# A change to a kernel

A Trainium2 kernel in Tile. Each change is traced through the code before it is run; then its result is given, and at the end why.

## The inputs

From the reference program:

~~~python
D_MODEL = 1024
BATCH = 1
SEQ = 256
DEPTH = 2
HEAD_DIM = 64
ATTN_BLOCK = 128
DIL_PATTERNS = ((128, 1), (512, 4), (2048, 16))
N_DIL = 3
DIL_HEADS = 6
CONV_WIDTH = 384
CONV_K = 3
NSA_Q_HEADS = 6
NSA_KV_HEADS = 2
NSA_GROUP = NSA_Q_HEADS // NSA_KV_HEADS
CMP_BLOCK = 32
CMP_STRIDE = 16
CMP_HIDDEN = 128
SEL_BLOCK = 64
N_SEL = 16
NSA_WINDOW = 512
N_NSA_BRANCH = 3
SWA_Q_HEADS = 6
SWA_KV_HEADS = 2
SWA_GROUP = SWA_Q_HEADS // SWA_KV_HEADS
SWA_WINDOW = 128
BRANCH_WIDTH = 384
N_BRANCH = 4
D_FF = 2816
N_EXPERTS = 8
TOP_K = 2
D_FF_EXPERT = 3584
PLE_DIM = 256
LN_EPS = 1e-5
ALPHA = (2 * DEPTH) ** 0.25
BETA = (8 * DEPTH) ** -0.25
NEG_INF = -1e30
DIL_WIDTH = N_DIL * DIL_HEADS * HEAD_DIM
NSA_KV_WIDTH = NSA_KV_HEADS * HEAD_DIM
SWA_KV_WIDTH = SWA_KV_HEADS * HEAD_DIM
N_IN = sum(COLUMN_SIZES)
kernel_name = 'hybrid_dilated_conv_nsa_swa_moe_deepnorm'
~~~

The reference program's inputs, by name, type and shape:

~~~text
x: float32 [1, 256, 1024]
p: float32 [2, 1, 256, 256]
w_in: float32 [2, 1024, 6418]
conv_w: float32 [2, 3, 384]
cmp_pos: float32 [2, 2, 32, 64]
cmp_w1: float32 [2, 2, 2048, 128]
cmp_b1: float32 [2, 2, 128]
cmp_w2: float32 [2, 2, 128, 64]
cmp_b2: float32 [2, 2, 64]
sinks: float32 [2, 6]
w_branch: float32 [2, 4, 384, 1024]
w_merge_gate: float32 [2, 4, 1024, 1024]
b_merge_gate: float32 [2, 4, 1024]
w_out: float32 [2, 1024, 1024]
ln_mix_g: float32 [2, 1024]
ln_mix_b: float32 [2, 1024]
ffn_w_gate: float32 [1, 1024, 2816]
ffn_w_up: float32 [1, 1024, 2816]
ffn_w_down: float32 [1, 2816, 1024]
w_router: float32 [1, 1024, 8]
b_router: float32 [1, 8]
moe_w_gate: float32 [1, 8, 1024, 3584]
moe_w_up: float32 [1, 8, 1024, 3584]
moe_w_down: float32 [1, 8, 3584, 1024]
ple_w: float32 [2, 256, 1024]
ple_gate_w: float32 [2, 1024, 1024]
ple_gate_b: float32 [2, 1024]
ln_ffn_g: float32 [2, 1024]
ln_ffn_b: float32 [2, 1024]
~~~

## The kernel

This version passes the check below. Parts that the changes do not touch are left out, as marked.

~~~python
from contextlib import ExitStack
import concourse.bass as bass
import concourse.tile as tile
from concourse import mybir
from concourse.masks import make_identity
F32 = mybir.dt.float32
F32R = mybir.dt.float32r
BF16 = mybir.dt.bfloat16
I32 = mybir.dt.int32
AF = mybir.ActivationFunctionType
ALU = mybir.AluOpType
AX = mybir.AxisListType
PSUM = bass.MemoryType.PSUM
P = 128
S = 256
NT = S // P
D = 1024
KD = D // P
DEPTH = 2
NF = 2816 // P
NE = 8
NBIG = 2
HP = P // 2
FE = 3584
NFB = FE // 512
NVC = 260
NV = 6 * NVC
WCOL = 4 * NVC
ALPHA = (2 * DEPTH) ** 0.25
EPS = 1e-5
BIG = 1e30
GELU_C = 0.7978845608028654
PP_CONV, PP_POS, PP_B1, PP_B2K, PP_BM, PP_N = 0, 9, 41, 43, 44, 76
Z_CMP, Z_QC, Z_KD, Z_CONV = 18, 22, 25, 29
RW_GM, RW_BM, RW_GF, RW_BF, RW_PB, RW_V2, RW_SK, RW_N = 0, 1024, 2048, 3072, 4096, 5120, 5184, 5190
def build(ctx, tc, d):
    nc = tc.nc
    v, sc, te, gp = nc.vector, nc.scalar, nc.tensor, nc.gpsimd
    sb = ctx.enter_context(tc.tile_pool(name="sb", bufs=1))
    dram = ctx.enter_context(tc.tile_pool(name="dram", bufs=1, space=bass.MemoryType.DRAM))
    NRAW, NWS, NGT, NZA = 3, 4, 16, 16
    def stile(shape, dt, tag, bufs=1, pool=sb):
        return pool.tile(shape, dt, tag=tag, name=tag, bufs=bufs)
# ... lines 44 to 50 left out
    def raw_half():
        if not spare:
            pair = stile([P, 2, WCOL], F32, "raw", NRAW)
            spare.extend((pair[:, 0], pair[:, 1]))
        return spare.pop(0)
    def raw_pair():
        spare.clear()
        return stile([P, 2, WCOL], F32, "raw", NRAW).rearrange("p a n -> p (a n)")
    def load(src, cols):
        raw = raw_half()
        nc.sync.dma_start(raw[:, :cols], src)
        return raw
    def split_into(hi, lo, src):
        return sc.copy(hi, src), v.tensor_tensor(lo, src, hi.bitcast(F32), ALU.subtract)
    def wsplit(src, cols):
        raw = load(src, cols)
        hi = stile([P, WCOL], F32R, "wh", NWS)
        lo = stile([P, WCOL], F32R, "wl", NWS)
        split_into(hi[:, :cols], lo[:, :cols], raw[:, :cols])
        return hi, lo
    def mm3(*jobs):
        late = []
        for ps, (ah, al), (bh, bl), asl, bsl, first, last, stream in jobs:
            te.matmul(ps, ah[asl], bh[bsl], start=first, stop=False)
            if stream == "a":
                te.matmul(ps, ah[asl], bl[bsl], start=False, stop=False)
                late.append((ps, al[asl], bh[bsl], last))
            else:
                te.matmul(ps, al[asl], bh[bsl], start=False, stop=False)
                late.append((ps, ah[asl], bl[bsl], last))
        for ps, lhs, rhs, last in late:
            te.matmul(ps, lhs, rhs, start=False, stop=last)
    def cs(c0, n):
        return (slice(None), slice(c0, c0 + n))
    def tok_proj(pss, n, wsrc, act, lag, keep=0):
        ws, kept = {}, []
        for k0 in range(n + lag):
            for t in range(NT):
                k = k0 - t * lag
                if not 0 <= k < n:
                    continue
                if k not in ws:
                    ws[k] = wsplit(wsrc(k), 1024)
                def step(k=k, t=t):
                    a, sl = act(k, t)
                    mm3(*[(pss[t][:, c * 512:(c + 1) * 512], a, ws[k], sl, cs(c * 512, 512), k == 0, k == n - 1, "b")
                          for c in range(2)])
                if t == NT - 1 and k >= n - keep:
                    kept.append(step)
                else:
                    step()
        return kept
    def feature_jobs(ps, w):
        return [(ps[:, :S], w, (xt_h, xt_l), cs(k * P, P), (slice(None), slice(None), k), k == 0, k == KD - 1, "a")
                for k in range(KD)]
    def rows_tile(i, off, n, tag="row", bufs=2):
        t = stile([P, n], F32, tag, bufs)
        nc.sync.dma_start(t, d["rows"][i:i + 1, off:off + n].broadcast_to([P, n]))
        return t
    xt_h = stile([P, NT, KD, P], F32R, "xth")
    xt_l = stile([P, NT, KD, P], F32R, "xtl")
# ... lines 112 to 128 left out
    def to_xt(bank, x, t):
        def half(q):
            ps = bank()
            for c in range(4):
                k = 4 * q + c
                te.transpose(ps[:, c * P:(c + 1) * P], x[:, k * P:(k + 1) * P], ident)
            split_into(xt_h[:, t, 4 * q:4 * q + 4, :], xt_l[:, t, 4 * q:4 * q + 4, :],
                       ps.rearrange("p (c n) -> p c n", c=4))
        return half
    with tc.tile_pool(name="psa", bufs=1, space=PSUM) as pa:
        def mm_ps():
            return pa.tile([P, 512], F32, tag="mm", name="mm", bufs=3)
        def po_ps():
            return pa.tile([P, 512], F32, tag="po", name="po", bufs=1)
        def sc_ps():
            return pa.tile([P, 1024], F32, tag="sc", name="sc", bufs=2)
        raw = raw_half()
        w0 = tuple(stile([P, WCOL], F32R, n, NWS) for n in ("wh", "wl"))
        for q in range(2):
            xr = stile([P, 4, S], F32, "x", 4)
            for a in range(0, 4, 2):
# ... lines 150 to 152 left out
                nc.sync.dma_start(raw[c], d["wz"][0, 0][c])
                split_into(*(z.rearrange("p t k n -> p k t n")[:, k:k + 2] for z in (xt_h, xt_l)),
                           xr[:, a:a + 2, :].rearrange("p k (t n) -> p k t n", t=NT))
                split_into(w0[0][c], w0[1][c], raw[c])
        pw_dram = dram.tile([NT, 2, P, 512], F32, name="pw_dram", tag="pw_dram")
        for i in range(DEPTH):
            with tc.tile_pool(name=f"mix{i}", bufs=1) as mp:
                def zmm(f):
                    w = w0 if i + f == 0 else wsplit(d["wz"][i, f], 1024)
                    ps = mm_ps()
                    mm3(*feature_jobs(ps, w))
                    return ps
                def ztile(f, scale=None, tag="za", bufs=NZA, off=0, width=S):
                    ps = zmm(f)
                    z = stile([P, width], F32, tag, bufs, mp)
                    if scale is None:
                        v.tensor_copy(z[:, off:off + S], ps[:, :S])
                    else:
                        sc.mul(z[:, off:off + S], ps[:, :S], scale)
                    return z
                NSC = -0.125
                za = {}
                def z_a(j):
                    for g in range(3):
                        za["q", g, j] = ztile(6 * j + 2 * g, NSC)
                        za["k", g, j] = ztile(6 * j + 2 * g + 1)
                vt = stile([P, NT, NV], F32, "vt", 1, mp)
                def z_v():
                    for c in range(6):
                        pst = [mm_ps() for _ in range(NT)]
                        w = [wsplit(d["wv"][i, 2 * c + half], WCOL) for half in range(2)]
                        for t in range(NT):
                            for half in range(2):
                                mm3(*[(pst[t][:, :NVC], (xt_h, xt_l), w[half],
                                       (slice(None), t, 4 * half + kk),
                                       cs(kk * NVC, NVC), half + kk == 0, half == 1 and kk == 3, "b")
                                      for kk in range(4)])
                        for t in range(NT):
                            (sc.copy if t else v.tensor_copy)(vt[:, t, c * NVC:(c + 1) * NVC], pst[t][:, :NVC])
                def branch_out(ps, hi, lo, scale):
                    sc.mul(hi, ps, scale)
                    v.scalar_tensor_tensor(lo, ps, scale, hi.bitcast(F32), ALU.mult, ALU.subtract)
                def new_branch():
                    return [(stile([P, S], F32R, "brh", 12, mp), stile([P, S], F32R, "brl", 12, mp)) for _ in range(3)]
                def soft_tile():
                    return stile([P, 3 * S], F32, "ms", 2, mp)
                def pt_tile():
                    return stile([P, 3 * S], F32, "pt", 2, mp)
                def sm(n):
                    return stile([P, n], F32, f"sm{n}", 6, mp)
                def softmax_rows(pe, st, spans):
                    n = len(spans)
                    for b, (o, w) in enumerate(spans):
                        sc.activation(pe[:, o:o + w], pe[:, o:o + w], AF.Exp, bias=st[:, b:b + 1], scale=-1.0,
                                      accum_out=st[:, n + b:n + b + 1])
                    v.reciprocal(st[:, 2 * n:3 * n], st[:, n:2 * n])
                def scale_rows(pe, f, spans):
                    for b, (o, w) in enumerate(spans):
                        v.tensor_scalar(pe[:, o:o + w], pe[:, o:o + w], f[:, b:b + 1], None, ALU.mult)
                def transposed(pe, nb):
                    pst = sc_ps()
                    for b in range(nb):
                        te.transpose(pst[:, b * P:(b + 1) * P], pe[:, b * P:(b + 1) * P], ident)
                    return pst
                def half(s):
                    return slice(64 * s, 64 * s + 64)
                def together(products, behind=False):
                    for n, (out, lhs, rhs, first, last) in enumerate(products):
                        ins = te.matmul(out, lhs, rhs, start=first, stop=last)
                        if n or behind:
                            tc.keep_in_program_order(ins)
                def pv(po, t, blocks):
                    todo = [blocks(s) for s in range(2)]
                    together([(po[half(s), t * P:(t + 1) * P], *todo[s][n], n == 0, n == len(todo[s]) - 1)
                              for n in range(len(todo[0])) for s in (1, 0)])
                def attn_a(j, br):
                    po = po_ps()
                    for t in range(NT):
                        nk = (t + 1) * P
                        n = 3 * nk
                        mask = (ma0 if t == 0 else ma1).rearrange("p g n -> p (g n)")
                        groups = ((0, 1),) if t == 0 else ((0,), (1,))
                        tiles = [sc_ps() for _ in groups]
                        pss = [tiles[0][:, 512 * s:] if t == 0 else tiles[s] for s in range(2)]
                        together([(pss[s][:, g * nk:(g + 1) * nk], za["q", g, j][half(s), t * P:(t + 1) * P],
                                   za["k", g, j][half(s), :nk], True, True) for g in range(3) for s in range(2)], t > 0)
                        where = {}
                        for heads in groups:
# ... lines 241 to 249 left out
                            pst = transposed(pe, 3 * nh * (t + 1))
                            pt = pt_tile()
                            sc.copy(pt[:, :nh * n], pst[:, :nh * n])
                            for b, s in enumerate(heads):
                                where[s] = pt[:, b * n:b * n + n]
                        def blocks(s):
                            return [(vt[:, kb, (g * 6 + 2 * j + s) * 64:(g * 6 + 2 * j + s) * 64 + 64],
                                     where[s][:, g * nk + kb * P:g * nk + (kb + 1) * P])
                                    for g in range(3) for kb in range(t + 1)]
                        pv(po, t, blocks)
                    branch_out(po[:, :S], br[j][0], br[j][1], 0.5)
                def attn_d(br, zq, zk):
                    for j in range(3):
                        po = po_ps()
                        tiles = [sc_ps() for _ in range(NT)]
                        together([(tiles[t][:, 512 * s:512 * s + (t + 1) * P], zq[j][half(s), t * P:(t + 1) * P],
                                   zk[half(s), :(t + 1) * P], True, True) for t in range(NT) for s in range(2)], j > 0)
                        pe = soft_tile()
                        st = sm(12)
                        es = sm(4)
                        spans = [(0, P), (P, P), (2 * P, S), (2 * P + S, S)]
                        for b, (o, w) in enumerate(spans):
                            t, s = divmod(b, 2)
                            h = 3 * s + j
                            v.tensor_tensor_reduce(pe[:, o:o + w], tiles[t][:, 512 * s:512 * s + w],
                                                   ma0[:, 0, :] if t == 0 else md1, 1.0, nsk[:, h:h + 1], ALU.add,
                                                   ALU.min, st[:, b:b + 1])
                            sc.activation(pe[:, o:o + w], pe[:, o:o + w], AF.Exp, bias=st[:, b:b + 1], scale=-1.0,
# ... lines 278 to 285 left out
                        pst = transposed(pe, 6)
                        pt = pt_tile()
                        sc.copy(pt, pst[:, :3 * S])
                        for t in range(NT):
                            pv(po, t, lambda s: [
                                (vt[:, kb, 1408 + s * 64:1408 + s * 64 + 64],
                                 pt[:, spans[2 * t + s][0] + kb * P:spans[2 * t + s][0] + (kb + 1) * P])
                                for kb in range(t + 1)])
                        branch_out(po[:, :S], br[j][0], br[j][1], 0.5)
                def compress():
                    gall = stile([P, 2, 16, 2, 16], F32, "row", 2)
                    gs = [gall[:, kv] for kv in range(2)]
                    for kv in range(2):
# ... lines 299 to 301 left out
                        for hd in range(2):
                            r = slice(64 * hd, 64 * hd + 64)
                            v.tensor_copy(f[0:64, hd, 0:256], ps[r, 0:256])
                            sc.copy(f[64:128, hd, 0:255], ps[r, 1:256])
# ... lines 306 to 323 left out
                    for kv in range(2):
                        c = slice(kv * 32, kv * 32 + 32)
                        v.tensor_scalar(hx[:, c], ps[:, kv * 64:kv * 64 + 32], pp[:, PP_B1 + kv:PP_B1 + kv + 1], None,
                                        ALU.add)
# ... lines 328 to 348 left out
                def nsa_gates():
                    gt = stile([P, NT, 3, 6], F32, "gtok", 1, mp)
                    flat = gt.rearrange("p t b h -> p t (b h)")
                    sc.activation(flat, vt[:, :, 1536:1554], AF.Tanh, scale=0.5)
                    v.tensor_scalar(flat, flat, 1.0, None, ALU.add)
                    v.tensor_scalar(gt[:, 0, 0, :], gt[:, 0, 0, :], vis, None, ALU.mult)
                    return gt
                def attn_c(br, zq, zs, zw, vc, gt):
# ... lines 357 to 359 left out
                    for j in range(3):
                        po = po_ps()
                        for t in range(NT):
                            nk = (t + 1) * P
                            mask = ma0[:, 0, :] if t == 0 else mc1
                            groups = ((0, 1),) if t == 0 else ((0,), (1,))
                            tiles = [sc_ps() for _ in groups]
                            pss = [tiles[0][:, 512 * s:] if t == 0 else tiles[s] for s in range(2)]
                            wo = 16 + nk if t == 0 else 512
                            together([(pss[s][:, o:o + w], zq[j][half(s), t * P:(t + 1) * P], z[half(s), :w], True, True)
                                      for z, o, w in ((zw, wo, nk), (zs, 0, 16 + nk)) for s in range(2)],
                                     j + t > 0)
                            where = {}
                            pc = pcs[(j + t) % 2]
                            for heads in groups:
# ... lines 375 to 399 left out
                                for b, s in enumerate(heads):
                                    te.transpose(pst[:, 512 + b * P:512 + (b + 1) * P], pc[:, s], ident)
                                pt = pt_tile()
                                sc.copy(pt[:, :512 + nh * P], pst[:, :512 + nh * P])
                                for b, s in enumerate(heads):
                                    where[s] = (pt[:, 2 * nk * b:2 * nk * (b + 1)], pt[:, 512 + b * P:512 + (b + 1) * P])
                            def blocks(s):
                                return [(vt[:, kb, 1152 + br_i * 128 + s * 64:1152 + br_i * 128 + s * 64 + 64],
                                         where[s][0][:, br_i * nk + kb * P:br_i * nk + (kb + 1) * P])
                                        for br_i in range(2) for kb in range(t + 1)] + [(vc[:, s], where[s][1])]
# ... lines 410 to 427 left out
                def gates(m):
                    gs = []
                    for j in range(KD):
                        w = wsplit(d["wmg"][i, m, j], 1024)
                        ps = mm_ps()
                        mm3(*feature_jobs(ps, w))
                        g = stile([P, S], F32, "gt", NGT, mp)
                        sc.activation(g, ps[:, :S], AF.Tanh, bias=bmh[:, m * 8 + j:m * 8 + j + 1], scale=0.5)
                        gs.append(g)
                    return gs
                def merge(m, br, gs, first, last):
                    for jp in range(4):
                        w = wsplit(d["wbr"][i, m, jp], 768)
                        for j2 in range(2):
                            j = 2 * jp + j2
                            ps = mm_ps()
                            mm3(*[(ps[:, :S], w, br[k], cs((j2 * 3 + k) * P, P), cs(0, S), k == 0, k == 2, "a")
                                  for k in range(3)])
                            dst = merged[j] if first else gs[j]
                            v.scalar_tensor_tensor(dst, gs[j], 1.0, ps[:, :S], ALU.add, ALU.mult)
                            if not first:
                                gp.tensor_tensor(merged[j], merged[j], gs[j], ALU.add)
                            if last:
                                hi = stile([P, S], F32R, "za", NZA, mp)
                                lo = stile([P, S], F32R, "za", NZA, mp)
                                split_into(hi, lo, merged[j])
                                m_split[j] = (hi, lo)
                br_a, br_b = new_branch(), new_branch()
# ... lines 456 to 466 left out
                def keep(ap, n, base, step, cm, fill=BIG):
                    gp.affine_select(ap, ap, pattern=[[step, n]], compare_op=ALU.is_ge, fill=fill, base=base,
                                     channel_multiplier=cm)
# ... lines 470 to 532 left out
                praw = stile([P, 2, S], F32, "ms", 2, mp)
                nc.sync.dma_start(praw, d["pt"][i])
                wp = stile([P, 3, WCOL], F32R, "vt", 1, mp)
                pe_h, pe_l = [], []
# ... lines 537 to 553 left out
                                        ALU.subtract)
                pso = [sc_ps() for _ in range(NT)]
                tok_proj(pso, KD, lambda k: d["wo"][i, k], lambda k, t: (m_split[k], cs(t * P, P)), 2)
                for t in range(NT):
                    for c in range(2):
                        ps = mm_ps()
                        ts, cc = cs(t * P, P), slice(c * 512, c * 512 + 512)
                        for k in range(2):
                            te.matmul(ps, pe_h[k][ts], wp[:, k, cc], start=(k == 0), stop=False)
                            te.matmul(ps, pe_l[k][ts], wp[:, k, cc], start=False, stop=False)
                        te.matmul(ps, pe_h[0][ts], wp[:, 2, cc], start=False, stop=False)
                        for n in range(2):
                            te.matmul(ps[:, n * S:(n + 1) * S], pe_h[1][ts], wl1[2 * c + n], start=False, stop=(n == 1))
                        for n in range(2):
                            o = stile([P, S], F32, "gt", NGT, mp)
                            sc.copy(o, ps[:, n * S:(n + 1) * S])
                            sc.dma_start(pw_dram[t, c][:, n * S:(n + 1) * S], o)
            with tc.tile_pool(name=f"chan{i}", bufs=1) as mp:
                x_new = []
                for t in range(NT):
                    xn = stile([P, D], F32, "x", 4)
                    def fill(c):
                        cc = cs(c * 512, 512)
                        v.scalar_tensor_tensor(xn[cc], x_tok[t][cc], ALPHA, pso[t][cc], ALU.mult, ALU.add)
                    layer_norm(xn, *rows, fill, to_xt(po_ps if t else mm_ps, xn, t))
                    x_new.append(xn)
                x_tok = x_new
                if i % 2 == 1:
                    route = moe_route(tc, d, stile, mm_ps, x_tok, xt_h, xt_l, split_into, mm3, ident, ones_bf)
                    moe_start, moe_run = moe(tc, d, mp, stile, route, split_into, raw_pair, (NRAW, NWS), ident)
                    moe_start(mm_ps)
                psg = [sc_ps() for _ in range(NT)]
                kept = tok_proj(psg, KD, lambda k: d["wpg"][i, k],
                                lambda k, t: ((xt_h, xt_l), (slice(None), t, k)), 2, 4 if i % 2 else 0)
                res, pb = [], []
                def embed(t):
                    if t == 0:
                        pb.append(rows_tile(i, RW_PB, D))
                    pw = [stile([P, 512], F32, "hl" if c else "hh", 2, mp) for c in range(2)]
                    for c in range(2):
                        nc.sync.dma_start(pw[c], pw_dram[t, c])
                    u = stile([P, D], F32, "x", 4)
                    v.tensor_tensor(u, psg[t], pb[0], ALU.add)
                    sc.activation(u, u, AF.Tanh, scale=0.5)
                    for c in range(2):
                        cc = cs(c * 512, 512)
                        v.scalar_tensor_tensor(u[cc], u[cc], 1.0, pw[c], ALU.add, ALU.mult)
                    if i % 2 == 0:
                        v.scalar_tensor_tensor(u, x_tok[t], ALPHA, u, ALU.mult, ALU.add)
                    res.append(u)
                for t in range(NT):
                    if kept:
                        kept.append(lambda t=t: embed(t))
                    else:
                        embed(t)
                if i % 2 == 0:
                    j = i // 2
                    psd = [sc_ps() for _ in range(NT)]
                    LAG = 4
                    def gate_up(f):
                        pair = []
                        for nm in ("fg", "fu"):
                            w = wsplit(d[nm][j, f], 1024)
                            ps = mm_ps()
                            mm3(*feature_jobs(ps, w))
                            pair.append(ps)
                        hs = stile([P, S], F32, "hs", 2, mp)
                        sc.activation(hs, pair[0][:, :S], AF.Silu)
                        v.tensor_tensor(hs, hs, pair[1][:, :S], ALU.mult)
                        hi = stile([P, S], F32R, "fh", LAG + 3, mp)
                        lo = stile([P, S], F32R, "fl", LAG + 3, mp)
                        split_into(hi, lo, hs)
                        return hi, lo
                    hs, wd = {}, {}
                    def down(f, t):
                        if not 0 <= f < NF:
                            return
                        if t == 0:
                            raw = load(d["fd"][j, f], 1024)
                            wd[f] = [stile([P, D], F32R, n, LAG + 2, mp) for n in ("dh", "dl")]
                            split_into(*wd[f], raw[:, :D])
                        mm3(*[(psd[t][:, c * 512:(c + 1) * 512], hs[f], wd[f], cs(t * P, P), cs(c * 512, 512),
                               f == 0, f == NF - 1, "b") for c in range(2)])
# ... lines 637 to 644 left out
                    for t in range(NT):
                        xn = res[t]
                        def fill(c):
                            cc = cs(c * 512, 512)
                            v.tensor_tensor(xn[cc], xn[cc], psd[t][cc], ALU.add)
                        layer_norm(xn, *rows, fill, to_xt(po_ps if t else mm_ps, xn, t))
                        x_new.append(xn)
                    x_tok = x_new
                else:
                    rows = []
                    moe_run((mm_ps, po_ps, sc_ps), kept, res, lambda:
                            rows.extend(rows_tile(i, o, D) for o in (RW_GF, RW_BF)), lambda t: v.scalar_tensor_tensor(res[t], x_tok[t], ALPHA, res[t], ALU.mult, ALU.add))
                    for t in range(NT):
                        xn = res[t]
                        layer_norm(xn, *rows, lambda c: None, lambda c: nc.sync.dma_start(
                            d["out"][t * P:(t + 1) * P, c * 512:(c + 1) * 512], xn[:, c * 512:(c + 1) * 512]))
def moe_route(tc, d, stile, mm_ps, x_tok, xt_h, xt_l, split_into, mm3, ident, ones_bf):
    nc = tc.nc
    v, sc, te, gp = nc.vector, nc.scalar, nc.tensor, nc.gpsimd
# ... lines 664 to 666 left out
    slots = [stile([P, P], F32, f"slots{n}") for n in range(2)]
    gp.iota(slots[0], pattern=[[1, P]], base=0, channel_multiplier=0, allow_small_or_imprecise_dtypes=True)
    gp.iota(slots[1].rearrange("p (h n) -> p h n", h=2), pattern=[[0, 2], [1, HP]], base=0, channel_multiplier=0,
            allow_small_or_imprecise_dtypes=True)
    wr = stile([P, KD * NE], F32, "wr")
# ... lines 672 to 675 left out
    wrl = stile([P, KD * NE], F32R, "wrl")
    split_into(wrh, wrl, wr)
    ps = mm_ps()
    mm3(*[(ps[:NE, :S], (wrh, wrl), (xt_h, xt_l), (slice(None), slice(k * NE, k * NE + NE)), (slice(None), slice(None), k),
           k == 0, k == KD - 1, "a") for k in range(KD)])
    lt = stile([NE, S], F32, "lt")
    v.tensor_scalar(lt, ps[:NE, :S], br, None, ALU.add)
    ps = mm_ps()
# ... lines 684 to 720 left out
    ps = mm_ps()
# ... lines 722 to 742 left out
    v.tensor_reduce(pos, hot, AX.X, ALU.add)
    over = stile([P, NE], F32, "over")
    cap = stile([P, NE], F32, "cap")
    v.tensor_scalar(cap, pos, float(NBIG), float(P - HP), ALU.is_lt, ALU.mult)
    v.tensor_scalar(cap, cap, float(HP), None, ALU.add)
    v.tensor_tensor(over, cnt, cap, ALU.subtract)
    most = stile([P, 1], F32, "cmax")
    v.tensor_reduce(most, over, AX.X, ALU.max)
    v.tensor_scalar(most, most, 0.0, None, ALU.max)
    cmi = stile([P, 1], I32, "cmi")
    v.tensor_copy(cmi, most)
    hot = stile(sq, F32, "hot")
    v.tensor_tensor(hot, pos.unsqueeze(1).broadcast_to(sq), eidx.unsqueeze(2).broadcast_to(sq), ALU.is_equal)
    prod = stile(sq, F32, "hprod", 2)
    v.tensor_tensor(prod, hot, eidx.unsqueeze(1).broadcast_to(sq), ALU.mult)
    order = stile([P, NE], F32, "order")
    v.tensor_reduce(order, prod, AX.X, ALU.add)
    orderi = stile([P, NE], I32, "orderi")
    v.tensor_copy(orderi, order)
    srank = stile(sh, F32, "srank")
    scomb = stile(sh, F32, "scomb")
    for dst, src in ((srank, rank), (scomb, comb)):
        for t in range(NT):
            prod = stile(sq, F32, "hprod", 2)
            v.tensor_tensor(prod, hot, src[:, t].unsqueeze(1).broadcast_to(sq), ALU.mult)
            v.tensor_reduce(dst[:, t], prod, AX.X, ALU.add)
    return dict(comb=comb, rank=rank, cap=cap, cmi=cmi, x=x_tok, slots=slots, idx=idx, order=orderi, srank=srank,
                scomb=scomb)
def moe(tc, d, mp, stile, r, split_into, raw_pair, bufs, ident):
    nc = tc.nc
    v, sc, te, gp = nc.vector, nc.scalar, nc.tensor, nc.gpsimd
    slots, x = r["slots"], r["x"]
    NRAW, NWS = bufs
    NMR = 8
    count = [0]
    def pair(src):
        n = count[0]
        count[0] += 1
        raw = stile([P, 2 * D], F32, "mraw", NMR, mp) if n % (NMR + NRAW) < NMR else raw_pair()[:, :2 * D]
        nc.sync.dma_start(raw, src)
        return raw[:, :D], raw[:, D:]
    def wsplit(raw):
        hi, lo = (stile([P, WCOL], F32R, x, NWS) for x in ("wh", "wl"))
        last[:] = split_into(hi[:, :D], lo[:, :D], raw)
        return hi, lo
    last = []
    def cols(c0, n):
        return (slice(None), slice(c0, c0 + n))
    mm, tr = te.matmul, te.transpose
    def mm3(jobs):
        late = []
        for ps, (ah, al), (bh, bl), asl, bsl, first, last_ in jobs:
            mm(ps, ah[asl], bh[bsl], start=first, stop=False)
            mm(ps, al[asl], bh[bsl], start=False, stop=False)
            late.append((ps, ah[asl], bl[bsl], last_))
        for ps, lhs, rhs, last_ in late:
            mm(ps, lhs, rhs, start=False, stop=last_)
    class Big:
        def __init__(self, bank, src, rk, wcol):
            self.src, self.wcol, self.bank = src, wcol, bank
            self.pm = stile([P, NT, P], F32, "pm", 2, mp)
            for t in range(NT):
                v.tensor_scalar(self.pm[:, t], slots[0], rk(t), None, ALU.is_equal)
            self.eh, self.el = (stile([P, KD, P], F32R, x) for x in ("xth", "xtl"))
            self.steps = [lambda q=q: self.gather(q) for q in range(4)] + [self.scatter_matrix]
        def gather(self, q):
            ps = self.bank()
            for k in range(2 * q, 2 * q + 2):
                for t in range(NT):
                    mm(ps[cols((k % 2) * P, P)], x[t][cols(k * P, P)], self.pm[:, t], start=(t == 0), stop=(t == NT - 1))
            split_into(self.eh[:, 2 * q:2 * q + 2], self.el[:, 2 * q:2 * q + 2],
                       ps[:, :2 * P].rearrange("p (c n) -> p c n", c=2))
        def scatter_matrix(self):
            self.pt = stile([P, S], F32R, "pt", 2, mp)
            ps = self.bank()
            for t in range(NT):
                tr(ps[cols(t * P, P)], self.pm[:, t], ident)
            sc.copy(self.pt, ps[:, :S])
        def gate_up(self, pb, f, between):
            pg, pu = pb.gu(), pb.gu()
            for kk in range(4):
                for raw, ps in zip(pair(self.src("mgu", f * 4 + kk)), (pg, pu)):
                    w = wsplit(raw)
                    mm3([(ps, (self.eh, self.el), w, (slice(None), 2 * kk + a), cols(a * 512, 512),
                          kk + a == 0, kk == 3 and a == 1) for a in range(2)])
                    between()
            return pg, pu
        def activate(self, gu, behind_split=True):
            pg, pu = gu
            h = stile([P, 512], F32, "h", 2, mp)
            with ExitStack() as behind:
                if last and behind_split:
                    behind.enter_context(tc.issue_after(last[0].ins))
                    behind.enter_context(tc.issue_after(last[1].ins))
                sc.activation(h, pg, AF.Silu)
                v.tensor_tensor(h, h, pu, ALU.mult)
            return h
        def transposed(self, ps, h):
            for a in range(4):
                tr(ps[cols(a * P, P)], h[cols(a * P, P)], ident)
            hh = stile([P, 512], F32R, "hh", 2, mp)
            hl = stile([P, 512], F32R, "hl", 2, mp)
            split_into(hh, hl, ps)
            return hh, hl
        def new_dn(self, pb):
            self.dn = pb.dn
        def down(self, ht, f, between=None):
            for a in range(4):
                if between is not None and a == 2:
                    between()
                n = 4 * f + a
                if a % 2 == 0:
                    raw = pair(self.src("md", n // 2))
                w = wsplit(raw[a % 2])
                mm3([(self.dn[c], ht, w, cols(a * P, P), cols(c * 512, 512), n == 0, n == 4 * NFB - 1)
                     for c in range(2)])
        def finish(self, ax, acc):
            ys = [stile([P, 2, 512], F32R, "ys", 2, mp) for _ in range(2)]
            def half(c):
                split_into(ys[c][:, 0], ys[c][:, 1], self.dn[c])
            def scatter(c, t):
                cc = cols(c * 512, 512)
                ps = ax()
                for part in range(2):
                    mm(ps, self.pt[cols(t * P, P)], ys[c][:, part], start=(part == 0), stop=(part == 1))
                v.scalar_tensor_tensor(acc[t][cc], ps, self.wcol(t), acc[t][cc], ALU.mult, ALU.add)
            return [lambda c=c: half(c) for c in range(2)] + \
                [lambda c=c, t=t: scatter(c, t) for c in range(2) for t in range(NT)]
    hidden = [stile([P, 512], F32, f"hsm{n}", 1, mp) for n in range(2)]
    scatters = [stile([P, 2, S], F32, f"pts{n}", 1, mp) for n in range(2)]
    made_small = [0]
    class Small:
        def __init__(self, bank, src, rk, wcol):
            self.src, self.wcol, self.bank = src, wcol, bank
            self.pm = stile([P, NT, P], F32, "pm", 2, mp)
            for t in range(NT):
                v.tensor_scalar(self.pm[:, t], slots[1], rk(t), None, ALU.is_equal)
            self.xe = stile([P, KD, HP], F32, "xes", 2, mp)
            self.turn = 0
            self.pt = scatters[made_small[0] % 2]
            made_small[0] += 1
            self.steps = [lambda q=q: self.gather(q) for q in range(2)] + [self.scatter_matrix]
        def gather(self, q):
            ps = self.bank()
            for k in range(4 * q, 4 * q + 4):
                for t in range(NT):
                    mm(ps[cols((k % 4) * HP, HP)], x[t][cols(k * P, P)], self.pm[:, t, :HP], start=(t == 0),
                              stop=(t == NT - 1))
            sc.copy(self.xe[:, 4 * q:4 * q + 4], ps[:, :4 * HP].rearrange("p (c n) -> p c n", c=4))
        def scatter_matrix(self):
            ps = self.bank()
            for t in range(NT):
                tr(ps[cols(t * P, P)], self.pm[:, t], ident)
            for c in range(2):
                half = slice(HP * c, HP * c + HP)
                sc.copy(self.pt[half, c], ps[half, :S])
        def gate_up(self, pb, f, between):
            ps = pb.gu()
            for kk in range(4):
                w = pair(self.src("mgu", f * 4 + kk))[::-1]
                for a in range(2):
                    k = 2 * kk + a
                    for s in range(2):
                        mm(ps[HP * s:HP * s + HP], self.xe[:, k], w[s][cols(a * 512, 512)], start=(k == 0),
                                  stop=(k == KD - 1))
                between()
            return ps
        def activate(self, ps, behind_split=True):
            h = hidden[self.turn]
            self.turn = 1 - self.turn
            sc.activation(h[:HP], ps[HP:], AF.Silu)
            v.tensor_tensor(h[:HP], h[:HP], ps[:HP], ALU.mult)
            return h
        def transposed(self, ps, h):
            for a in range(4):
                tr(ps[cols(a * P, P)], h[cols(a * P, P)], ident)
            ht = stile([P, 4, HP], F32, "hts", 2, mp)
            sc.copy(ht, ps.rearrange("p (a n) -> p a n", a=4)[:, :, :HP])
            return ht
        def new_dn(self, pb):
            self.dn = pb.dns
        def down(self, ht, f, between=None):
            for a in range(4):
                if between is not None and a == 2:
                    between()
                n = 4 * f + a
                if a % 2 == 0:
                    raw = pair(self.src("md", n // 2))
                w = raw[a % 2]
                for c in range(2):
                    mm(self.dn[HP * c:HP * c + HP], ht[:, a], w[cols(c * 512, 512)], start=(n == 0),
                              stop=(n == 4 * NFB - 1))
        def finish(self, ax, acc, apart=False):
            y = stile([P, 512], F32, "ysm", 1, mp)
            def copy():
                sc.copy(y, self.dn)
            def scatter(c, t):
                cc = cols(c * 512, 512)
                ps = ax()
                rows = slice(HP * c, HP * c + HP) if apart else slice(None)
                mm(ps, self.pt[rows, c, t * P:(t + 1) * P], y[rows], start=True, stop=True)
                v.scalar_tensor_tensor(acc[t][cc], ps, self.wcol(t), acc[t][cc], ALU.mult, ALU.add)
            return [copy] + [lambda c=c, t=t: scatter(c, t) for t in range(NT) for c in range(2)]
    LEAD, TRAIL = 2, 4
    bigs, smalls = list(range(NBIG)), [NE - 1, *range(NBIG, NE - 1)]
    following = dict([*zip(bigs, bigs[1:]), *zip(smalls, smalls[1:])])
    rest = [(i, f) for i in bigs for f in range(NFB)]
    steps = NFB * len(smalls) - LEAD - TRAIL
    blocks = []
    for n, b in enumerate((i, f) for i in smalls for f in range(NFB)):
# ... lines 953 to 956 left out
    def source(i):
        if i == NE - 1:
            return lambda nm, n: d[nm][0, n]
        def src(nm, n):
            if i not in ids:
                ids[i] = nc.values_load(r["order"][0:1, i:i + 1], engines=[mybir.EngineType.SP], min_val=0, max_val=NE - 1,
                                        skip_runtime_bounds_check_because="a sum over a one-hot row of 0 to 7")
            return d[nm][bass.ds(ids[i], 1), n].rearrange("o p c -> p (o c)")
        return src
    def make(i, bank):
        if i == NE - 1:
            return Small(bank, source(i), lambda t: r["rank"][:, t, 0:1], lambda t: r["comb"][:, t, 0:1])
        return (Big if i < NBIG else Small)(bank, source(i), lambda t: r["srank"][:, t, i:i + 1],
                                            lambda t: r["scomb"][:, t, i:i + 1])
    first = []
    def start(bank):
        first.append(make(smalls[0], bank))
        for step in first[0].steps:
            step()
    class Banks:
        def __init__(self, one, other, two):
            self.gu, self.two, self.held = one, two, None
            self.pair, self.turn = (other, lambda: self.banks()[1][:, 512:]), 1
        def banks(self):
            if self.held is None:
                self.held = self.two(), self.two()
            return self.held
        @property
        def dn(self):
            a = self.banks()[0]
            return a[:, :512], a[:, 512:]
        @property
        def dns(self):
            return self.banks()[1][:, :512]
        def ax(self):
            self.turn = 1 - self.turn
            return self.pair[self.turn]()
    def run(banks, early, acc, final_rows, residual):
        pb = Banks(*banks)
        ax = pb.ax
        side = []
        for n in range(2):
            v.memset(hidden[n][HP:], 0.0)
            for c in range(2):
                v.memset(scatters[n][HP * (1 - c):HP * (1 - c) + HP, c], 0.0)
        def between():
            todo = early if early else side
            if todo:
                todo.pop(0)()
        with tc.manual_schedule(engines={mybir.EngineType.PE}):
            made = {smalls[0]: first[0]}
            waiting = {Big: None, Small: None}
            for n, (i, f) in enumerate(blocks):
                cur = made[i]
                kind = type(cur)
                while f == 0 and any(step in side for step in cur.steps):
                    between()
                if waiting[kind] is not None and waiting[kind][3] == []:
                    side.insert(0, waiting[kind][4])
                last_big = waiting[Big] if kind is Small and (bigs[-1], NFB - 1) in blocks[:n] else None
                if last_big is not None and last_big[3] == []:
                    side.insert(0, last_big[4])
                coming = bigs[0] if n == 0 else following.get(i) if f == (2 if kind is Small else NFB - 1) else None
                alone = n > 0 and kind is Small and blocks[n + 1:n + 2] != [] and blocks[n + 1][0] < NBIG and len(side) == 0
                gu = cur.gate_up(pb, f, (lambda: None) if alone else between)
                while early:
                    between()
                if coming is not None:
                    made[coming] = make(coming, ax)
                    side.extend(made[coming].steps)
                if n == len(blocks) - 12:
                    final_rows()
                if n in (4, 5):
                    side.append(lambda t=n - 4: residual(t))
                for w in ([last_big] if last_big is not None else []) + ([waiting[kind]] if waiting[kind] is not None else []):
                    po, ph, pf, ht, _ = w
                    while not ht:
                        between()
                    if n == len(blocks) - 1 and po is cur:
                        h = cur.activate(gu, False)
                        ht_last = []
                        po.down(ht[0], pf, lambda: ht_last.append(cur.transposed(ax(), h)))
                        cur.down(ht_last[0], f)
                        break
                    po.down(ht[0], pf)
                    waiting[type(po)] = None
                    if pf == NFB - 1:
                        side.extend(po.finish(ax, acc))
                else:
                    h = cur.activate(gu)
                    if f == 0:
                        cur.new_dn(pb)
                    ht = []
                    turn = lambda o=cur, h=h, ht=ht: ht or ht.append(o.transposed(ax(), h))
                    waiting[kind] = (cur, h, f, ht, turn)
                    if kind is Small and blocks[n + 1][0] < NBIG:
                        side.insert(1, turn)
# ... lines 1054 to 1059 left out
        def others(src, rk, wc):
            o = Big(ax, src, lambda t: rk[:, t:t + 1], lambda t: wc[:, t:t + 1])
            for step in o.steps:
                step()
            o.new_dn(pb)
            for f in range(NFB):
                h = o.activate(o.gate_up(pb, f, lambda: None))
                o.down(o.transposed(ax(), h), f)
            for step in o.finish(ax, acc):
                step()
        with tc.If(most > 0):
            with tc.For_i(0, NE, 1) as e:
                sh = [P, NT, NE]
                hot = stile(sh, F32, "ohot", 1, mp)
# ... lines 1074 to 1081 left out
                v.tensor_tensor(rk, rk, base, ALU.subtract)
                others(lambda nm, n: d[nm][bass.ds(e, 1), n].rearrange("o p c -> p (o c)"), rk, wc)
                v.tensor_scalar(ecur, ecur, 1.0, None, ALU.add)
            rk = stile([P, NT], F32, "ork", 1, mp)
            v.tensor_scalar(rk, r["rank"][:, :, 0], -float(HP + P), None, ALU.add)
            others(lambda nm, n: d[nm][0, n], rk, r["comb"][:, :, 0])
    return start, run
def _layout(a):
    import numpy as np
    f = {k: np.asarray(x) for k, x in a.items()}
    def kt(w, n):
        *lead, k, m = w.shape
        return w.reshape(*lead, k // P, P, m).swapaxes(-3, -2).reshape(*lead, P, k // P * m)
    def ktiles(w):
        *lead, k, m = w.shape
        w = w.reshape(*lead, k // P, P, m // P, P)
        n = len(lead)
        w = w.transpose(*range(n), n + 2, n + 1, n, n + 3)
        return w.reshape(*lead, m // P, P, k)
# ... lines 1101 to 1107 left out
    def span(nm, c, n):
        return np.arange(off[nm] + c, off[nm] + c + n)
    def pair(nm, j):
        return np.concatenate([span(nm, j * 64, 64), span(nm, (3 + j) * 64, 64)])
    def za(j):
        return [span(nm, (g * 6 + 2 * j) * 64, P) for g in range(3) for nm in ("qa", "ka")]
# ... lines 1114 to 1152 left out
    out["xt"] = x.T.reshape(KD, P, S).transpose(1, 0, 2)
    out["pt"] = f["p"].reshape(DEPTH, S, 2, P).transpose(0, 3, 2, 1)
    pp = np.zeros((DEPTH, P, PP_N), x.dtype)
    pp[:, :, PP_CONV:PP_CONV + 9] = f["conv_w"].reshape(DEPTH, 3, 3, P).transpose(0, 3, 2, 1).reshape(DEPTH, P, 9)
# ... lines 1157 to 1166 left out
def kernel(**inputs):
# ... lines 1168 to 1173 left out
    for k, a in arrays.items():
        d[k] = nc.dram_tensor(f"in_{k}", a.shape, mybir.dt.from_np(a.dtype), kind="ExternalInput").ap()
    d["out"] = nc.dram_tensor("out_0", (S, D), F32, kind="ExternalOutput").ap()
    with tile.TileContext(nc) as tc, ExitStack() as ctx:
        build(ctx, tc, d)
    r = run_bass_kernel_spmd(nc, [{f"in_{k}": a for k, a in arrays.items()}], core_ids=[0])
    return r.results[0]["out_0"].reshape(1, S, D)
~~~

## The check

Each version is built for the chip and then run in the instruction-level simulator with its race detector on. The run must end, and the outputs must be finite and agree with the reference within bounds. A version can fail by a data race, a semaphore race, a deadlock, NaN or inf, wrong values, a read of memory that it has not written, or a refusal by the build. The simulator fills memory that was never written with NaN and refuses most reads of bytes that still belong to an earlier tile. Tile gives a tile its slot at its first write; tiles of one tag take their slots in the order in which the code first writes them, while other ready work may be reordered; a deadlock over slots is found when the kernel is built.

## Change 1, to the kernel above

~~~diff
--- before.py
+++ after.py
@@ -584,12 +584,12 @@
                     moe_start(mm_ps)
                 psg = [sc_ps() for _ in range(NT)]
                 kept = tok_proj(psg, KD, lambda k: d["wpg"][i, k],
-                                lambda k, t: ((xt_h, xt_l), (slice(None), t, k)), 2, 4 if i % 2 else 0)
+                                lambda k, t: ((xt_h, xt_l), (slice(None), t, k)), 2, 2 if i % 2 else 0)
                 res, pb = [], []
                 def embed(t):
                     if t == 0:
                         pb.append(rows_tile(i, RW_PB, D))
-                    pw = [stile([P, 512], F32, "hl" if c else "hh", 2, mp) for c in range(2)]
+                    pw = [stile([P, 512], F32, "hl" if c else "hh", 2 - i % 2, mp) for c in range(2)]
                     for c in range(2):
                         nc.sync.dma_start(pw[c], pw_dram[t, c])
                     u = stile([P, D], F32, "x", 4)
@@ -773,7 +773,7 @@
     v, sc, te, gp = nc.vector, nc.scalar, nc.tensor, nc.gpsimd
     slots, x = r["slots"], r["x"]
     NRAW, NWS = bufs
-    NMR = 8
+    NMR = 10
     count = [0]
     def pair(src):
         n = count[0]
@@ -813,7 +813,7 @@
             split_into(self.eh[:, 2 * q:2 * q + 2], self.el[:, 2 * q:2 * q + 2],
                        ps[:, :2 * P].rearrange("p (c n) -> p c n", c=2))
         def scatter_matrix(self):
-            self.pt = stile([P, S], F32R, "pt", 2, mp)
+            self.pt = stile([P, S], F32R, "pt", 1, mp)
             ps = self.bank()
             for t in range(NT):
                 tr(ps[cols(t * P, P)], self.pm[:, t], ident)
@@ -829,7 +829,7 @@
             return pg, pu
         def activate(self, gu, behind_split=True):
             pg, pu = gu
-            h = stile([P, 512], F32, "h", 2, mp)
+            h = stile([P, 512], F32, "h", 1, mp)
             with ExitStack() as behind:
                 if last and behind_split:
                     behind.enter_context(tc.issue_after(last[0].ins))
@@ -840,8 +840,8 @@
         def transposed(self, ps, h):
             for a in range(4):
                 tr(ps[cols(a * P, P)], h[cols(a * P, P)], ident)
-            hh = stile([P, 512], F32R, "hh", 2, mp)
-            hl = stile([P, 512], F32R, "hl", 2, mp)
+            hh = stile([P, 512], F32R, "hh", 1, mp)
+            hl = stile([P, 512], F32R, "hl", 1, mp)
             split_into(hh, hl, ps)
             return hh, hl
         def new_dn(self, pb):
@@ -857,17 +857,18 @@
                 mm3([(self.dn[c], ht, w, cols(a * P, P), cols(c * 512, 512), n == 0, n == 4 * NFB - 1)
                      for c in range(2)])
         def finish(self, ax, acc):
-            ys = [stile([P, 2, 512], F32R, "ys", 2, mp) for _ in range(2)]
+            ys = [None, None]
             def half(c):
-                split_into(ys[c][:, 0], ys[c][:, 1], self.dn[c])
+                ys[c] = [stile([P, 512], F32R, x, 1, mp) for x in ("hh", "hl")]
+                split_into(*ys[c], self.dn[c])
             def scatter(c, t):
                 cc = cols(c * 512, 512)
                 ps = ax()
                 for part in range(2):
-                    mm(ps, self.pt[cols(t * P, P)], ys[c][:, part], start=(part == 0), stop=(part == 1))
+                    mm(ps, self.pt[cols(t * P, P)], ys[c][part], start=(part == 0), stop=(part == 1))
                 v.scalar_tensor_tensor(acc[t][cc], ps, self.wcol(t), acc[t][cc], ALU.mult, ALU.add)
-            return [lambda c=c: half(c) for c in range(2)] + \
-                [lambda c=c, t=t: scatter(c, t) for c in range(2) for t in range(NT)]
+            return [f for c in range(2) for f in
+                    (lambda c=c: half(c), *(lambda c=c, t=t: scatter(c, t) for t in range(NT)))]
     hidden = [stile([P, 512], F32, f"hsm{n}", 1, mp) for n in range(2)]
     scatters = [stile([P, 2, S], F32, f"pts{n}", 1, mp) for n in range(2)]
     made_small = [0]
@@ -916,7 +917,7 @@
         def transposed(self, ps, h):
             for a in range(4):
                 tr(ps[cols(a * P, P)], h[cols(a * P, P)], ident)
-            ht = stile([P, 4, HP], F32, "hts", 2, mp)
+            ht = stile([P, 4, HP], F32, "hts", 1, mp)
             sc.copy(ht, ps.rearrange("p (a n) -> p a n", a=4)[:, :, :HP])
             return ht
         def new_dn(self, pb):
@@ -1003,7 +1004,7 @@
             todo = early if early else side
             if todo:
                 todo.pop(0)()
-        with tc.manual_schedule(engines={mybir.EngineType.PE}):
+        with tc.manual_schedule(engines={mybir.EngineType.PE, mybir.EngineType.SP}):
             made = {smalls[0]: first[0]}
             waiting = {Big: None, Small: None}
             for n, (i, f) in enumerate(blocks):
~~~

### Trace

1. The hunks, in order.
 - `tok_proj(psg, ..., 2 if i % 2 else 0)`: layer 1 defers two projection steps instead of four; touches `sc` banks and the `wh`/`wl` rings.
 - `embed`: in layer 1, `hh` and `hl` drop to one slot each; shapes unchanged.
 - `NMR = 10`: tag `mraw` gains two slots of [128, 2048] F32.
 - `Big.scatter_matrix`: tag `pt` in the chan pool, 2 to 1 slot.
 - `Big.activate`: tag `h`, 2 to 1.
 - `Big.transposed`: tags `hh`, `hl`, 2 to 1.
 - `Big.finish`: tag `ys` disappears; each half is now an `hh`/`hl` pair; the order becomes half 0, two scatters, half 1, two scatters.
 - `Small.transposed`: tag `hts`, 2 to 1.
 - `manual_schedule`: SP joins PE in program order.

2. Deferred steps. `kept` holds t = 1 steps with `k >= n - keep`, so k = 6 and 7, each bound to `ws[k]`. The t = 1 steps for k = 0..5 run inline. The ring has NWS = 4 slots, and the held splits are the two newest. Each `kept` step issues matmuls into `psg[1]`, then `embed(0)` and `embed(1)` follow, and `while early: between()` empties the list within the first block. k = 6 and 7 still come after k = 0..5, so `start` and `stop` keep their places. Closed.

3. `embed` with one slot. `pw[0]` is `hh` and `pw[1]` is `hl`. `embed(0)` loads both and reads both through `v.scalar_tensor_tensor(u[cc], u[cc], 1.0, pw[c], ...)`. `embed(1)` writes them again. The second load waits for vector reads that are already earlier in the code, and those reads depend on `psg` and `pb`, both earlier. The SP wait is therefore finite. Closed.

4. Space. `mraw` gains 2 x 8192 = 16384 bytes per partition. Removed: `pt` 1024, `h` 2048, `hh` 2048, `hl` 2048, `ys` 2 x 4096 = 8192, `hts` 1024; sum 16384. Net change is zero if the tags are padded alike. Closed.

5. `h` with one slot. `activate` for f writes `h` after gate_up f; `transposed` for f-1 read the earlier `h` before that, because `while not ht: between()` and `po.down(ht[0], pf)` run ahead of `h = cur.activate(gu)`. At the last block `h` belongs to whatever `cur` is; if it is Small, `hidden` is used. Closed.

6. `pt` with one slot. Question: is the second Big's scatter matrix written before the first Big's is last read? There are two Bigs, NBIG = 2, experts slots 0 and 1, NFB = 7.
 - Block (0, 6): `coming = following.get(i) if f == (2 if kind is Small else NFB - 1)` gives 1. So `made[1] = make(1, ax)` and `side.extend(made[coming].steps)` queue gather 0..3 and `scatter_matrix` of Big 1. Then down runs for (0, 5), and `waiting[Big]` becomes (Big 0, f = 6).
 - Small blocks in between, if any, take only `waiting[Small]`; `last_big` needs `(bigs[-1], NFB - 1) in blocks[:n]`, which is (1, 6), not yet seen. They cannot run Big 0's last down.
 - Block (1, 0): `while f == 0 and any(step in side for step in cur.steps): between()` empties every step of Big 1, `scatter_matrix` included, before `gate_up`. Only afterwards does the `for w in` loop call `po.down(ht[0], 6)` for Big 0 and, as `pf == NFB - 1`, `side.extend(po.finish(ax, acc))`.
 Thus in code order `sc.copy(self.pt, ps[:, :S])` of Big 1 comes before all four `mm(ps, self.pt[cols(t * P, P)], ...)` of Big 0. The left-out lines of the block list can move Small blocks about, but not this order.

7. Can the scheduler get around this by delaying that ACT copy? With one `pt` slot, the copy of Big 1 needs Big 0's tile released, which needs all four Big 0 scatter matmuls. Those run on PE in program order. `ax` alternates two banks: `pair = (other, lambda: self.banks()[1][:, 512:])`, with `other` = `po_ps`, whose tag has one slot. Big 1's `scatter_matrix` transposes `pm` into one of the two, and only the delayed copy reads it out.
 - If that bank is `po`, the next `po` tile cannot get the slot until the copy has read the old one.
 - If it is the held `sc` half, the next write into those columns has a write-after-read dependency on the copy.
 Big 0's finish calls `ax()` four times in a row or interleaved with other users, so by the second call at latest the copy's bank is demanded, by a scatter or by an earlier transposition. That PE instruction waits for the copy; the copy waits for the scatter matmuls at or behind that instruction on PE. The cycle is closed whichever bank it was, and reordering ACT cannot cut it. With two slots the copy had a free slot of its own. This is certain on every schedule.

8. `hh`/`hl` shared with finish. Big 0's finish puts half 0, scatter (0,0), scatter (0,1) in `side`; the next Big block does `side.insert(0, waiting[kind][4])`, the transposition of (1, 0). If that lands between half 0 and its scatters, its `hh` write needs `ys[0]` released while the scatters sit behind it on PE, and down for (1, 0) needs that `hh`. Whether they land so depends on how many pops occur, which the omitted block list decides. Possible, not needed.

9. `hts`. At the last block, `po.down(ht[0], pf, ...)` with a = 2 calls `transposed` for `cur`. The new `ht` copy waits for matmuls a = 2, 3 of the old one. PE meets the four transposes, which do not need the copy, then a = 2, 3, then the new down. No cycle.

10. SP in program order. `pair` loads take slots whose readers come earlier in the code, and `final_rows` waits on earlier `row` tiles. Extra waiting, but no cycle is visible here.

11. Weighing. The `pt` cycle of steps 6 and 7 is met on every schedule and concerns slots, so the build itself should find it before any data moves; step 8 may add a second cycle of the same kind. No data fault precedes it. The forecast is a deadlock over the single `pt` slot between Big 1's copy and Big 0's scatters.

Verdict before the run: it deadlocks (chance of passing: 4 in 100).

### Result

The version deadlocked.

~~~text
DeadlockException: Deadlock detected!
Tile pt_13274 (needed by I-13277, InstTensorCopy from kernel.py::820) is waiting for a slot of tag 'pt' (without tag= or offset=, a tile's tag is its name) of pool 'chan1' (bufs=1); all of that tag's slots are held by pt_11368.
Tile wh_13416 (needed by I-13418, InstTensorCopy from kernel.py::64) is waiting for a slot of tag 'wh' (without tag= or offset=, a tile's tag is its name) of pool 'sb' (bufs=4); all of that tag's slots are held by wh_13357, wh_13375, wh_13394, wh_13404.
Tile mraw_13519 (needed by I-13520, InstDMACopy from kernel.py::782) is waiting for a slot of tag 'mraw' (without tag= or offset=, a tile's tag is its name) of pool 'chan1' (bufs=10); all of that tag's slots are held by mraw_13290, mraw_13296, mraw_13305, mraw_13318, mraw_13324, mraw_13330, mraw_13336, mraw_13342, mraw_13480, mraw_13509.
If the tiles on a line above must be live at the same time, raise bufs= for their tag or give some of them another tag.
  line 1178, in kernel: with tile.TileContext(nc) as tc, ExitStack() as ctx:
~~~

## Trying a fix

Steps 6 and 7 found this fault: `pt_13274`, Big 1's copy at line 820, waits for the one `pt` slot of `chan1`, held by Big 0's `pt_11368`. Queueing Big 1's `scatter_matrix` behind Big 0's `finish` restores the order without the 1024 bytes of a second slot.

~~~diff
--- before.py
+++ after.py
@@ -1025,5 +1025,5 @@
                 if coming is not None:
                     made[coming] = make(coming, ax)
-                    side.extend(made[coming].steps)
+                    side.extend(made[coming].steps[:-1] if coming in bigs[1:] else made[coming].steps)
                 if n == len(blocks) - 12:
                     final_rows()
@@ -1044,4 +1044,6 @@
                     if pf == NFB - 1:
                         side.extend(po.finish(ax, acc))
+                        if type(po) is Big and kind is Big:
+                            side.append(cur.scatter_matrix)
                 else:
                     h = cur.activate(gu)
~~~

Big 0's four scatters now precede Big 1's transposes on PE, so the single slot is free in time. Big 1 holds one of two `pm` slots longer, but each Small empties its own steps before the next is made. No space is added. The remaining risk is step 8: seven queued items must be popped before the next Big transposition; two Small blocks between, likely in the left-out list, would suffice. Chance of passing: 77 in 100.

The patched version stopped with an error in the simulator.

~~~text
RuntimeError: Attempt to read from psum tensor sc_11289 but that data is in the middle of an accumulation group. 
~~~

### A second try, on top of the first

The build now ends, so the `pt` deadlock is gone; the first patch made this new fault. `sc_11289` is read inside an open group. `Banks` keeps `dn` and `dns` in held `sc` tiles, and a Small's `copy` must be popped before the next expert's first `down` reopens `dns`. `Big.finish` queued six items; the appended `scatter_matrix` made seven. If Big 1's first block likely precedes a Small block with f = 0, four pops leave three items, and that block's loop appends the Small's five behind them. The next block pops its turn and those three, so `copy` misses by one; with six items it is the fourth pop. The repair must keep the order without an extra item, so the last scatter and `scatter_matrix` share one.

~~~diff
--- before.py
+++ after.py
@@ -1045,5 +1045,6 @@
                         side.extend(po.finish(ax, acc))
                         if type(po) is Big and kind is Big:
-                            side.append(cur.scatter_matrix)
+                            tail = side.pop()
+                            side.append(lambda tail=tail, o=cur: (tail(), o.scatter_matrix()))
                 else:
                     h = cur.activate(gu)
~~~

The queue after Big 0's `finish` is back to six items, so the Small's `copy` is popped where it was in the change, before its bank is reopened. PE still issues all four scatters before Big 1's transposes, and the alternation of `ax` gives the two parts of the joined item different banks. No space is added. The risk left is that the omitted block list puts the overrun elsewhere, or that Big 1's queue, one item shorter, shifts a pop. Chance of passing: 77 in 100.

The patched version passed the check.

The run confirms that placing Big 1's matrix after Big 0's scatters cures the fault, though the patched version was not run on a chip. "restores the order" is wrong: before the change the matrix came first, so the order is new. Where the Big blocks fall was a guess at left-out lines. The error of the first try names only the tile `sc_11289`; that its reader was a Small's `copy`, late by one pop, is inferred from that guess, and the pass with six items agrees with it. Given up are building that matrix early and freeing its `pm` slot sooner. The space hunks were not tested alone.

## Why change 1 failed

The rule is the check's: tiles of one tag are first written in code order, so with one slot a writer that comes before the old tile's last readers in the code has to wait for them. That wait is a deadlock when those readers, held in program order on PE, stand at or behind an instruction that itself waits for the writer. Before the change the second `pt` slot let both matrices live at once.

The first try showed a second rule: a PSUM region may not be read while an accumulation group is open in it, which is the simulator's own refusal. The Trainium skill's page on PSUM says that the hardware allows a synchronised read of a partial sum, but a `copy` issued after the next expert's first `down` would take that expert's sums instead of its own. Items in `side` are popped by count, so their number decides whether `copy` reads `self.dn` before a new `down` with `start=(n == 0)` opens the next group. Joining two items kept the count at six and left both orders intact.

On a chip. The build stops while the instructions are being ordered, so no program exists and nothing reaches a chip.

The trace in hindsight. Steps 6 and 7 decided it, and their order of copy and scatters holds. The message confirms the `pt` wait; the bank that closes the cycle is not named.

Steps 6 and 7 miscount: four scatters of two parts each (`for part in range(2)`) make eight matmuls on Big 0's `self.pt`, not four. Their conclusion stands.

Step 4 recounts to 16384 bytes each way. Step 8 left open whether the shared `hh`/`hl` would close a cycle. The patched version keeps that sharing and passed, so its blocks and pops do not bring it about; that rests on the count of items in `side`. Step 10's SP order also stands in the patched version and did not by itself deadlock. The trace did not weigh how many pops a Small's `copy` has before its bank is reopened, which the first try ran into.

To carry over. When a tag's `bufs` is cut to one, find the last reader of the old tile and the first writer of the next in code order, including work queued in lists such as `side`; if the writer comes first and the reader's engine is held in program order, look for the cycle. When mending it by moving queued work, recount the items, for other work may depend on being popped in time.
